# A change to a kernel

A Trainium2 kernel in Tile. Each change is traced through the code before it is run; then its result is given, and at the end why.

## The inputs

From the reference program:

~~~python
D_MODEL = 2048
BATCH = 1
SEQ = 512
DEPTH = 1
CHUNK = 64
N_META = 16
Q_BLOCK = 128
N_BRANCH = 2
BRANCH_WIDTH = D_MODEL // 2
HD_A = 128
H_A = BRANCH_WIDTH // HD_A
KV_A = H_A // 2
ROT_A = HD_A // 4
H_IDX = D_MODEL // 128
D_IDX = 64
ROT_IDX = D_IDX // 4
TOPK_MAX = 256
DK_B = 128
H_B = BRANCH_WIDTH // DK_B
DV_B = BRANCH_WIDTH // H_B
ROPE_THETA = 500000.0
EPS = 1e-6
SPLIT_SIZES = (H_A * HD_A, KV_A * HD_A, KV_A * HD_A, BRANCH_WIDTH,
               H_IDX * D_IDX, D_IDX, H_IDX,
               H_B * DK_B, H_B * DK_B, H_B * DV_B, BRANCH_WIDTH,
               N_BRANCH * D_MODEL)
N_IN = sum(SPLIT_SIZES)
kernel_name = "hybrid_dsa_hgrn2_gated_merge"
_drawn_inputs = setup_inputs
def setup_inputs(seed: int = 0) -> dict:
    key = jax.random.key(seed)
    ks = jax.random.split(key, 12)
    f32 = jnp.float32
    D = D_MODEL
    return {
        "x": jax.random.normal(ks[0], (BATCH, SEQ, D), f32),
        "meta_tokens": jax.random.normal(ks[1], (N_META, D), f32),
        "hgrn_lb_logits": 0.1 * jax.random.normal(ks[2], (DEPTH + 1, H_B * DK_B), f32),
        "norm_g": 1.0 + 0.02 * jax.random.normal(ks[3], (DEPTH, D), f32),
        "w_in": jax.random.normal(ks[4], (DEPTH, D, N_IN), f32) * D ** -0.5,
        "q_norm_g": 1.0 + 0.02 * jax.random.normal(ks[5], (DEPTH, HD_A), f32),
        "k_norm_g": 1.0 + 0.02 * jax.random.normal(ks[6], (DEPTH, HD_A), f32),
        "idx_k_norm_g": 1.0 + 0.02 * jax.random.normal(ks[7], (DEPTH, D_IDX), f32),
        "hgrn_out_norm_g": 1.0 + 0.02 * jax.random.normal(ks[8], (DEPTH, DV_B), f32),
        "w_branch": jax.random.normal(ks[9], (DEPTH, N_BRANCH, BRANCH_WIDTH, D), f32) * BRANCH_WIDTH ** -0.5,
        "w_out": jax.random.normal(ks[10], (DEPTH, D, D), f32) * D ** -0.5,
    }
def setup_inputs(seed=0):
    import zlib
    import numpy as np
    out = dict(_drawn_inputs(seed))
    spreads = {}
    factors = {'meta_tokens': 2.792,
     'hgrn_lb_logits': 8.0,
     'norm_g': 5.187,
     'q_norm_g': 8.0,
     'k_norm_g': 8.0,
     'idx_k_norm_g': 8.0,
     'hgrn_out_norm_g': 8.0}
    for name, (base, spread) in spreads.items():
        noise = np.random.default_rng([zlib.crc32(name.encode()), seed]).standard_normal(out[name].shape)
        drawn = base * np.exp(spread * noise) if base else spread * noise
        out[name] = __import__('jax').numpy.asarray(drawn.astype(out[name].dtype))
    for name, factor in factors.items():
        out[name] = (out[name] * factor).astype(out[name].dtype)
    return out
~~~

## The kernel

This version passes the check below. Parts that the changes do not touch are left out, as marked.

~~~python
from contextlib import ExitStack
import numpy as np
import concourse.bass as bass
import concourse.tile as tile
from concourse import mybir
from concourse._compat import with_exitstack
F32 = mybir.dt.float32
F32R = mybir.dt.float32r
BF16 = mybir.dt.bfloat16
U8 = mybir.dt.uint8
AF = mybir.ActivationFunctionType
OP = mybir.AluOpType
AX = mybir.AxisListType.X
D = 2048
# ... lines 15 to 17 left out
KT = D // 128
# ... lines 19 to 22 left out
C_QA, C_KA, C_VA, C_ZA, C_QI, C_KI, C_QB, C_FB, C_IB, C_ZB, C_G = (
# ... lines 24 to 26 left out
KQ = (144, 272, 400, 528)
WAIT = object()
FIRST = ((0, 2), ("m", 2), (0, 1), ("m", 1), (1, 3), (0, 1), ("m", 1), (1, 1))
NEXT = {(0, 0): (1,), (0, 2): (0, "m", 1), (0, 5): (0, "m", 1), (0, 6): (2,), (0, 7): (2,), (0, 8): (3,),
        (0, 9): (2, 3), (0, 10): (2, 3), (0, 11): (3,), (0, 13): (3,), (0, 15): (2, 3), (1, 2): (2, 3),
        (1, 6): (2,)}
SPLITS = {(0, 3): 2, (0, 4): 3, (1, 9): 4, (1, 12): 5}
LAT = 180.0
# ... lines 35 to 50 stand in the diff
            w = self.wr.get(a.tensor.name)
            if w:
                t = max(t, w[0] + (SAME[eng] if w[1] == eng else LAT))
        for a in outs:
            w = self.ac.get(a.tensor.name)
# ... lines 56 to 61 stand in the diff
            if not w or w[0] < e:
                self.ac[a.tensor.name] = (e, eng)
        for a in outs:
            self.wr[a.tensor.name] = (e, eng)
            self.ac[a.tensor.name] = (e, eng)
        return e + LAT
    @staticmethod
    def n(ap):
# ... lines 70 to 73 left out
    def mm(self, out, lhsT, rhs, start, stop, loose=False):
        n = self.n(rhs)
        if rhs.dtype == F32R:
            c = max(108.0, n * 0.4167 + 2.7)
        else:
            c = max(1.63 * lhsT.shape[1], n * 1.667)
        if loose:
            self.nc.tensor.matmul(out, lhsT, rhs, start=start, stop=stop, skip_group_check=True)
        else:
            self.nc.tensor.matmul(out, lhsT, rhs, start=start, stop=stop)
        return self.at("pe", c, [out], [lhsT, rhs])
    def tr(self, out, in_, ident):
        self.nc.tensor.transpose(out, in_, ident)
        return self.at("pe", 107.0, [out], [in_])
    def act(self, out, in_, f, **kw):
        self.nc.scalar.activation(out, in_, f, **kw)
        outs = [out] + ([kw["accum_out"]] if "accum_out" in kw else [])
        ins = [in_] + [v for v in kw.values() if not isinstance(v, (int, float)) and v is not kw.get("accum_out")]
        return self.at("act", 60 + 0.833 * self.n(in_), outs, ins)
    def tt(self, out, a, b, op):
        self.nc.vector.tensor_tensor(out, a, b, op=op)
        return self.at("dve", 65 + 1.042 * self.n(out), [out], [a, b])
    def ptt(self, out, a, b, op):
# ... lines 97 to 104 left out
    def ts(self, out, a, s1, s2, op0, op1=None):
# ... lines 106 to 124 left out
class Slots:
    def __init__(self, core, pool, tags, shape, space):
        self.core, self.pool, self.shape = core, pool, shape
        self.free = list(tags)
        self.last = {t: (0.0, "pe") for t in tags}
# ... lines 130 to 133 left out
    def get(self, name, dt=F32):
        assert self.free, "out of " + name
        t = min(self.free, key=lambda x: self.last[x][0])
        self.free.remove(t)
        self.peak = max(self.peak, self.total - len(self.free))
        self.k += 1
        a = self.pool.tile(self.shape, dt, name=f"{name}_{self.k}", tag=t)
        nm = a.tensor.name
        self.tag[nm] = t
        self.core.ac[nm] = self.last[t]
        return a
    def put(self, *aps):
        for a in aps:
            nm = a.tensor.name
            t = self.tag.pop(nm)
            self.last[t] = self.core.ac.get(nm, (0.0, "pe"))
            self.free.append(t)
    def add(self, tags):
        self.free += tags
        self.total += len(tags)
        for t in tags:
            self.last[t] = (self.core.clk["pe"], "pe")
@with_exitstack
def hybrid_kernel(ctx, tc, x, meta, vecs, w_in, rows, w_branch, w_out,
# ... lines 158 to 160 left out
    cp = ctx.enter_context(tc.tile_pool(name="consts", bufs=1))
    wp = ctx.enter_context(tc.tile_pool(name="weights", bufs=1))
    sp = ctx.enter_context(tc.tile_pool(name="slots", bufs=1))
    pp = ctx.enter_context(tc.tile_pool(name="psum", bufs=1, space=bass.MemoryType.PSUM))
    E = Core(nc)
    S = Slots(E, sp, [f"s{i}" for i in range(NSLOT)], [128, T], None)
    B1 = Slots(E, pp, [f"b{i}" for i in range(6)], [128, 512], None)
    B2 = Slots(E, pp, ["c0"], [128, 2, 512], None)
    tasks = []
    class Task:
        def __init__(self, gen, prio):
            self.gen, self.prio, self.t, self.done = gen, prio, 0.0, False
        def step(self):
            try:
                r = next(self.gen)
            except StopIteration:
                self.done = True
                tasks.remove(self)
                return True
            if r is WAIT:
                return False
            self.t = r or 0.0
            return True
    def spawn(gen, prio=1):
        t = Task(gen, prio)
        i = len(tasks)
        while i and tasks[i - 1].prio > prio:
            i -= 1
        tasks.insert(i, t)
        return t
    def pump(limit=3000.0):
        moved = True
        while moved:
            moved = False
            for t in list(tasks):
                now = E.clk["pe"]
                lim = limit if t.prio < 5 else min(limit, 1200.0)
                if t.t + MARGIN <= now and E.clk["dve"] < now + lim and E.clk["act"] < now + limit:
                    if not t.done and t.step():
                        moved = True
                        break
    def finish(t):
        z = 0
        while not t.done:
            z += 1
            if z > 3000:
                stuck("finish")
            pump(1e9)
            if t.done:
                break
            nxt = [u for u in tasks if u.t > E.clk["pe"]]
            if nxt:
                E.clk["pe"] = max(E.clk["pe"], min(u.t for u in nxt))
            else:
                any(u.step() for u in list(tasks)) or stuck("fin")
# ... lines 216 to 228 left out
    def slots(name, n=1, dt=F32):
        return [S.get(name, dt) for _ in range(n)]
    def slot(name, dt=F32):
        return S.get(name, dt)
# ... lines 233 to 245 left out
    ident = cp.tile([128, 128], F32, name="ident")
# ... lines 247 to 276 left out
    SEVEN = (("11", "11", "x", 0), ("s3", "t3", "y", 0), ("12", "21", "x", 1), ("s2", "t2", "v", 0),
# ... lines 278 to 281 left out
    class Job:
        def __init__(self, kind, c0, nc_, meta=False, mv=None, kts=KT, done=None, req=None, n=0, pre=None):
            self.kind, self.c0, self.ncols, self.meta, self.kts = kind, c0, nc_, meta, kts
            self.done, self.req, self.n, self.pre = done, req, n, pre
            self.mv = mv
            step = 8
            self.chunks = []
            for k0 in range(0, kts, step):
                ch = {"job": self, "k0": k0, "nk": step, "c0": c0, "ncols": nc_, "i": len(stream)}
                stream.append(ch)
                self.chunks.append(ch)
                ch["prep"] = len(preps_)
                preps_.append(ch)
    class Pair:
        def __init__(self, kind, c0, c1, k0, k1, nk, ncols, n=0, done=None, meta=0):
            self.kind, self.c0, self.n, self.done, self.nk, self.ncols = kind, c0, n, done, nk, ncols
            self.meta, self.pre, self.req = meta, None, None
            self.raw, self.did = {}, set()
            for nm, c, k in (("11", c0, k0), ("21", c1, k0), ("22", c1, k1), ("12", c0, k1)):
                ch = self.raw[nm] = {"job": self, "k0": k, "nk": nk, "c0": c, "ncols": ncols, "i": len(stream)}
                stream.append(ch)
            self.first = self.raw["11"]["i"]
            self.ops = []
            for nm in (x[0] for x in SEVEN):
                op = {"pair": self, "name": nm, "prep": len(preps_)}
                preps_.append(op)
                self.ops.append(op)
    state = {"dma": 0, "split": 0, "held": 0, "lazy": False}
# ... lines 310 to 313 left out
    def load_chunk(ch):
        j, i = ch["job"], ch["i"]
        r = wp.tile([128, 1024], F32, name=f"raw{i}", tag=f"raw{i % NRAW}")
        nk, k0, c0, nc_ = ch["nk"], ch["k0"], ch["c0"], ch["ncols"]
        src = {"br": w_branch[0, j.n], "out": w_out[0]}.get(j.kind, w_in2)
# ... lines 319 to 326 left out
    def split_upto(i):
        while state["split"] <= min(i, len(preps_) - 1):
            k = state["split"]
            ch = preps_[k]
            if "pair" in ch:
                prep_op(k, ch)
            else:
                split_chunk(k, ch)
            state["split"] += 1
    pend = []
    def flush():
        while pend:
            pend.pop(0)()
    def hi_lo(k, src, m, then=None, lazy=False):
        h = wp.tile([128, 1024], F32R, name=f"wh{k}", tag=f"wh{k % NWS}")
        l = wp.tile([128, 1024], F32R, name=f"wl{k}", tag=f"wl{k % NWS}")
        E.act(h[:, :m], src, AF.Copy)
        def lo():
            (E.ptt if k < 6 else E.tt)(l[:, :m], src, h[:, :m].bitcast(F32), OP.subtract)
            if then:
                then()
        if lazy:
            pend.append(lo)
        else:
            lo()
        return h, l
    def split_chunk(k, ch):
        load_upto(ch["i"])
        m = ch["nk"] * ch["ncols"]
        r, nk, n = ch["raw"], ch["nk"], ch["ncols"]
        ch["h"], ch["l"] = [], []
        if k < 4:
            for g in range(2):
# ... lines 360 to 366 stand in the diff
        else:
            h, l = hi_lo(k, r[:, :m], m)
            ch["h"] = [h[:, n * i:n * i + n] for i in range(nk)]
            ch["l"] = [l[:, n * i:n * i + n] for i in range(nk)]
        load_upto(ch["i"] + NRAW)
    def sum_w(pr, nm):
        if nm in pr.did:
            return
        pr.did.add(nm)
        load_upto(pr.first + {"s3": 1, "s2": 2, "s1": 2, "s4": 3}[nm])
        r = {c: ch["raw"] for c, ch in pr.raw.items() if "raw" in ch}
        if nm == "s3":
            E.dma_add(r["21"], r["11"])
        elif nm == "s2":
            E.tt(r["21"], r["21"], r["22"], OP.add)
        elif nm == "s1":
            E.tt(r["11"], r["21"], r["11"], OP.subtract)
        else:
            E.dma_add(r["12"], r["21"])
    STANDS = {"11": "11", "s3": "21", "12": "12", "s2": "21", "s1": "11", "22": "22", "s4": "12"}
    def prep_op(k, op):
        pr, nm = op["pair"], op["name"]
# ... lines 389 to 398 left out
    cvec = cp.tile([128, 35], F32, name="cvec")
# ... lines 400 to 442 left out
    hH, hL = [], []
    def prep(half, kt):
# ... lines 445 to 448 left out
        pb = B1.get("px")
# ... lines 450 to 485 left out
        pb = yield from pair("pki")
# ... lines 487 to 523 left out
        pb = yield from pair("pki")
# ... lines 525 to 530 left out
        for c0, n, v in ((0, 272, pb[:, 0, :272]), (272, 256, pb[:, 1, :256])):
# ... lines 532 to 538 left out
    def idx_task(j, xq):
# ... lines 540 to 548 left out
        st_ = slots("qst", 2, F32R)
        for i, (hi, lo) in enumerate(((slice(0, 64), slice(64, 128)), (slice(64, 128), slice(0, 64)))):
# ... lines 551 to 596 left out
    def topk_task():
        ws = slot("tk")
        for qt in (3, 2, 1, 0):
# ... lines 600 to 603 left out
            src = sc
            for r in range(TOPK // 8):
                E.dve([m8], [src], kq, lambda v: v.max(m8, src))
                e = E.dve([w], [src, m8], kq, lambda v: v.match_replace(w, m8, src, NEG))
                src = w
# ... lines 609 to 615 left out
    mt = cp.tile([128, 256], F32, name="mt")
# ... lines 617 to 643 left out
        pb = yield from bank("pka")
# ... lines 645 to 650 left out
        pb = yield from bank("pka")
# ... lines 652 to 659 left out
        pb = yield from bank("pkm")
# ... lines 661 to 670 left out
    def va_task(g, xv):
# ... lines 672 to 675 left out
        pb = yield from bank("pva")
# ... lines 677 to 680 left out
        st_ = vM[g]
# ... lines 682 to 696 left out
    yd = [[tc.dram_tile([128, 512], F32, name=f"yd{n}_{h}") for h in range(8)] for n in range(2)]
    zd = [tc.dram_tile([128, 512], F32, name=f"zd{h}") for h in range(8)]
    def spill(to, s, e, n=512):
# ... lines 700 to 705 left out
        E.wr[s.tensor.name] = (E.clk["pe"] + 4000.0, "dma")
# ... lines 707 to 726 left out
        while prev and not prev.done or g not in va_tasks or not (ka_tasks[g].done and va_tasks[g].done):
# ... lines 728 to 730 left out
        pb = yield from bank("pqa")
# ... lines 732 to 738 left out
        pb = yield from bank("pqa")
# ... lines 740 to 747 left out
        while not topk_tasks or g not in va_tasks or not all(
                t.done for t in (topk_tasks[0], ka_tasks[g], va_tasks[g], *pv_tasks[:h - 1])):
# ... lines 750 to 791 left out
    pv_tasks = []
# ... lines 793 to 812 left out
        pb, e = yield from turn(3)
# ... lines 814 to 868 left out
    def hgrn_task(h, prev):
# ... lines 870 to 879 left out
        pb = yield from bank("phv")
# ... lines 881 to 890 left out
        pb = yield from bank("phd")
# ... lines 892 to 900 left out
        nxt = 0
# ... lines 902 to 940 left out
        pb = yield from bank("phk")
# ... lines 942 to 951 left out
        pb = yield from bank("phs")
# ... lines 953 to 986 left out
        if h == 7:
            S.put(at)
            B2.put(LB[0])
        yield e
        on_tasks.append(spawn(gate_task(h, on), 1))
    def gate_task(h, on):
        while "z" not in hg[h]:
            yield WAIT
        z = yield from held("z", hg[h]["z"])
        pb = yield from bank("pht")
        for c in range(4):
            e = E.tr(pb[:, 128 * c:128 * c + 128], on[:, 128 * c:128 * c + 128], ident)
        S.put(on)
        yield e
        e = E.stt(z[:, :512], pb, cvec[:, 34:35], z[:, :512], OP.mult, OP.mult)
# ... lines 1002 to 1007 stand in the diff
        E.act(s[:80, 272:528], b[:80, 1, :256], AF.Copy)
        B2.put(b)
        spawn(ki_task(s), 0)
    def d_qi(j):
        def f(b):
            s = slot("xqi")
            E.act(s[:, :512], b, AF.Copy)
            B1.put(b)
            spawn(idx_task(j, s), 1)
        return f
    ka_tasks, va_tasks, qa_tasks, hg_tasks = {}, {}, [], []
    def d_za(h):
        def f(b):
            s = slot("zs")
            E.act(s[:, :512], b, AF.Silu)
            B1.put(b)
            spawn(spill(zd[h], s, E.wr[s.tensor.name][0]), 0)
        return f
    def r_za(h):
        return lambda s: spawn(spill(zd[h], s, E.wr[s.tensor.name][0]), 0)
    def r_ka(g):
        def f(s):
            ka_tasks[g] = spawn(ka_task(g, hold(s)), 1)
        return f
    def r_va(g):
        def f(s):
            va_tasks[g] = spawn(va_task(g, hold(s)), 1)
        return f
    def r_qa(h):
        return lambda s: qa_tasks.append(spawn(qa_task(h, hold(s, 512), qa_tasks[-1] if qa_tasks else None), 1))
    def r_qb(h):
        def f(s):
            if h == 0:
                spawn(lb_task(), 1)
            hg.setdefault(h, {})["q"] = hold(s, 512)
        return f
    def r_fb(h):
        def f(s):
            E.act(s[:, :528], s[:, :528], AF.Identity, scale=lbt[:, h, 1:2], bias=lbt[:, h, 0:1])
            hg.setdefault(h, {})["f"] = hold(s)
        return f
    def r_ib(h):
        def f(s):
            hg[h]["v"] = hold(s)
            hg_tasks.append(spawn(hgrn_task(h, hg_tasks[-1] if hg_tasks else None), 1))
        return f
    def r_zb(h):
        def f(s):
            hg[h]["z"] = hold(s, 512)
# ... lines 1057 to 1063 stand in the diff
    def tops_task():
        lo, hi, f, m = slice(0, 256), slice(256, 512), slice(16, 272), slice(272, 528)
        for k in range(8):
            yield from room(8 - k % 2)
            if k % 2 == 0:
                t3 = slot("t3")
            r1, r2, t1, c = slots("tr", 4)
            d = t3[:, 256 * (k % 2):256 * (k % 2) + 256]
            E.tt(r1[:, :512], hH[k][:, 16:528].bitcast(F32), hL[k][:, 16:528].bitcast(F32), OP.add)
            yield E.tt(r2[:, :512], hH[8 + k][:, 16:528].bitcast(F32), hL[8 + k][:, 16:528].bitcast(F32), OP.add)
            E.tt(t1[:, lo], r1[:, lo], r1[:, hi], OP.subtract)
            E.tt(t1[:, hi], t1[:, lo], r2[:, hi], OP.add)
            E.tt(d, r1[:, hi], r2[:, hi], OP.subtract)
            e = E.tt(c[:, lo], r2[:, lo], t1[:, hi], OP.subtract)
            S.put(r1, r2)
            yield e
            a, b, t4 = slots("tT", 3, F32R)
            E.act(a[:, :512], t1[:, :512], AF.Copy)
            E.act(t4[:, lo], c[:, lo], AF.Copy)
            E.tt(b[:, :512], t1[:, :512], a[:, :512].bitcast(F32), OP.subtract)
            e = E.tt(t4[:, hi], c[:, lo], t4[:, lo].bitcast(F32), OP.subtract)
            S.put(t1, c)
            fm = slice(0, 272)
            TB[k] = {"11m": (hH[k][:, fm], hL[k][:, fm]), "21m": (hH[8 + k][:, fm], hL[8 + k][:, fm]),
                     "11": (hH[k][:, f], hL[k][:, f]), "t3": (hH[k][:, m], hL[k][:, m]),
                     "21": (hH[8 + k][:, f], hL[8 + k][:, f]), "22": (hH[8 + k][:, m], hL[8 + k][:, m]),
                     "t1": (a[:, lo], b[:, lo]), "t2": (a[:, hi], b[:, hi]), "t4": (t4[:, lo], t4[:, hi]),
                     "tiles": (a, b, t4), "t3f": d, "t3s": t3}
            yield e
    def place_t3(k0):
        for k in range(k0, k0 + 4):
            h, l = TB[k]["t3"]
            E.act(h, TB[k]["t3f"], AF.Copy)
            E.tt(l, TB[k]["t3f"], h.bitcast(F32), OP.subtract)
# ... lines 1098 to 1104 stand in the diff
            z += 1
            if z > 3000:
                stuck("slots")
            keep[0] = 0
            pump(1e9)
            if len(S.free) < n:
                E.clk["pe"] += 200
    def lack_bank(n=1):
        z = 0
        while len(B1.free) < n:
            z += 1
            if z > 3000:
                stuck("bank")
            pump(1e9)
            if len(B1.free) < n:
                E.clk["pe"] += 200
    def copy(o, i):
        E.act(o, i, AF.Copy)
# ... lines 1123 to 1125 left out
        E.act(o, i, AF.Tanh, scale=0.5)
    def run_pair(pr, nxt, late, last):
        bk, W, m, t = {}, slice(0, 256), pr.meta, {}
        (f0, d0), (f1, d1) = pr.done
        def c2(b):
            p1 = t["p1"]
            E.tt(p1[:, 256:512], p1[:, W], b, OP.subtract)
            E.tt(p1[:, W], bk["y"][:, W], p1[:, 256:512], OP.subtract)
            B1.put(bk["y"], bk["v"])
        def c11(b):
            lack()
            t["r1"] = slot("r1")
            E.tt(t["r1"][:, 256:512], t["p1"][:, W], b, OP.subtract)
        def c01(b):
            E.tt(t["r1"][:, W], t["p1"][:, W], b, OP.add)
            B1.put(bk["w"])
        def c10(b):
            E.tt(t["r0"][:, m + 256:m + 512], t["p1"][:, 256:512], b, OP.add)
            B1.put(bk["z"])
            S.put(t["p1"])
        combine = {3: c2, 4: c11, 5: c01, 6: c10}
        for i, (wn, tn, bn, on_) in enumerate(SEVEN):
# ... lines 1148 to 1156 left out
            for k in range(8):
                th, tl = TB[k][tn + "m" if wide else tn]
                st_ = k == 0 and not on_
# ... lines 1160 to 1179 left out
            elif i == 2:
                lack()
                t["r0"] = slot("r0")
                f0(t["r0"][:, :256 + m], b)
                B1.put(bk["x"])
                if nxt:
                    sum_w(nxt, "s3")
            if last and i > 4:
                flush()
            if late:
                late.pop(0)()
            if i == 5:
                def fin(s=t["r1"], f=f1, d=d1):
                    if f != copy:
                        f(s[:, :512], s[:, :512])
                    d(s)
                late.append(fin)
            elif i == 6:
                def fin(s=t["r0"], f=f0, d=d0, m=m):
                    if f != copy:
                        f(s[:, m + 256:m + 512], s[:, m + 256:m + 512])
# ... lines 1201 to 1219 stand in the diff
    def load_xq(c):
        for i in range(2):
            for j in range(2):
                q = XQ[c, i, j] = slot("xq")
                nc.scalar.dma_start(q[:, :512].rearrange("p (b n) -> p b n", b=2), quarter(x, c, i, j))
    def store_q(c, i, j):
        q = XQ[c, i, j]
        nc.sync.dma_start(quarter(out, c, i, j), q[:, :512].rearrange("p (b n) -> p b n", b=2))
        S.put(q)
# ... lines 1229 to 1235 stand in the diff
                finish(t)
            if nxt:
                load_xq(nxt.c0)
        q = lambda i, j: XQ[c, i, j][:, al]
        for i, (wn, tn, _, _) in enumerate(SEVEN):
            op = pr.ops[i]
            split_upto(op["prep"] + 2)
            if i == 2:
                od["go"] = True
            ends = nxt is None and i == 6
            for tb, kk in [(tb, kk) for tb in range(2) for kk in range(4)] if ends else \
                    [(tb, kk) for kk in range(4) for tb in range(2)]:
                o = OB[i][:, 256 * tb:256 * tb + 256]
                th, tl = (a[:, 128 * tb:128 * tb + 128] for a in TM[4 * r + kk][tn])
                a, z = r == kk == tb == 0, r == 1 and kk == 3
                E.mm(o, th, op["h"][kk], a, False, loose=True)
                E.mm(o, th, op["l"][kk], False, False, loose=True)
                E.mm(o, tl, op["h"][kk], False, z, loose=True)
                if ends and kk == 3:
                    hv = slice(256 * tb, 256 * tb + 256)
# ... lines 1256 to 1259 left out
            if r == 1 and not ends:
                if i == 0:
                    p1 = od["p1"] = slot("op")
# ... lines 1263 to 1273 left out
                elif i == 5:
                    E.tt(q(1, 0), q(1, 0), b, OP.add)
                    store_q(c, 1, 0)
                elif i == 6:
                    E.tt(q(0, 1), q(0, 1), b, OP.add)
                    store_q(c, 0, 1)
            if i == 0:
                sum_w(pr, "s2")
                sum_w(pr, "s1")
            split_upto(op["prep"] + 3)
            if i == 0:
                sum_w(pr, "s4")
            elif i == 1 and nxt:
                sum_w(nxt, "s3")
            if r == 1:
                if i == 0:
                    E.act(p1[:, al], b, AF.Copy)
                    E.ptt(q(0, 0), q(0, 0), p1[:, al], OP.add)
                elif i == 3:
                    E.ptt(q(1, 1), q(1, 1), od["p1"][:, al], OP.add)
# ... lines 1294 to 1386 stand in the diff
        for ts in (hg_tasks, on_tasks) if n else (qa_tasks, pv_tasks):
            for t in ts:
                finish(t)
        for t in spills[n]:
            finish(t)
    mask_t = []
    nclass0 = 9 + NZA // 2
    jobs = [Job("in", C_KI, 80, True, done=d_kiwi)]
    jobs += [Job("in", C_QI + 128 * j, 128, done=d_qi(j)) for j in range(8)]
    jobs += [Job("in", C_ZA + 128 * j, 128, done=d_za(j)) for j in range(NZA)]
    jobs[3].pre = lambda: t_task.append(spawn(tops_task(), 2))
    jobs[6].pre = lambda: spawn(consts(), 2)
    jobs[nclass0].pre = lambda: mask_t.append(spawn(make_masks(), 5))
    jobs[-1].pre = lambda: sum_w(jobs[ji], "s3")
    nclass = len(jobs)
    gates = [(n, j) for n in ORDER for j in range(0, 16, 2)]
    def gate_pair():
        n, j = gates.pop(0)
        c = C_G + D * n + 128 * j
# ... lines 1406 to 1414 left out
                (C_IB + 128 * h, C_ZB + 128 * h, NM, ((copy, r_ib(h)), (silu, r_zb(h))))]
    order = []
    for h in range(8):
        order += hgrn_pairs(h)
    order += [za_pair(h) for h in range(NZA, 8, 2)]
    for g in range(4):
        order += attn_pairs(g)
    order += [gate_pair() for _ in list(gates)]
# ... lines 1423 to 1434 stand in the diff
        E.mm(o, ch["h"][kk], mh, a, False)
        E.mm(o, ch["h"][kk], ml, False, False)
        E.mm(o, ch["l"][kk], mh, False, z)
    stream[1], stream[2] = stream[2], stream[1]
    preps_[1], preps_[2] = preps_[2], preps_[1]
    load_upto(3)
    load_x(2, nc.sync)
    load_x(3, nc.sync)
    load_upto(NRAW - 1)
# ... lines 1444 to 1459 stand in the diff
    split_upto(1)
    step(0)
    step("m")
    kb, qb = B2.get("pg"), B1.get("pg")
    preps = iter([(i, kt) for i in range(2) for kt in range(KT)][1:])
    def prep_next():
        p = next(preps, None)
        if p:
            prep(*p)
    prep_next()
    for half in range(2):
# ... lines 1471 to 1476 stand in the diff
                    o = kb[:80, half, :n]
                else:
                    c = slice(16 + 256 * half, 272 + 256 * half)
                    o = qb[:, 256 * half:256 * half + 256]
                mm3(o, jobs[ji].chunks[kt // 8], kt % 8, kt, hH[kt][:, c], hL[kt][:, c], kt == 0, kt == KT - 1)
            for b in NEXT.get((half, kt), ()):
                step(b)
            if (half, kt) in SPLITS:
                split_upto(SPLITS[half, kt])
            if (half, kt) == (1, 8):
                load_consts()
    jobs[0].done(kb)
    jobs[1].done(qb)
    S.put(*junk, *early)
    for k in E.clk:
        E.clk[k] = max(E.clk[k], E.clk["pe"]) + (2500.0 if k in ("dve", "act") else 0.0)
    npair, late = 0, []
    first_out = min(i for i, j in enumerate(jobs) if j.kind == "out")
    for ji, job in enumerate(jobs[2:], 3):
        need[0] = 1 + jobs[ji].meta if ji < len(jobs) else 0
        if job.pre:
            job.pre()
        if job.req:
            job.req()
# ... lines 1501 to 1507 stand in the diff
                OB.extend(B1.get("po") for _ in range(6))
                OB.append(B2.get("po")[:, 0])
                load_xq(0)
            nxt = jobs[ji] if ji < len(jobs) else None
            run_out(job, nxt)
            continue
        z = 0
        while len(B1.free) < 1 + job.meta:
            z += 1
            if z > 3000:
                stuck("job")
            pump(1e9)
            if len(B1.free) < 1 + job.meta:
                E.clk["pe"] += 200
        if job.meta:
            b = [B1.get("pg"), B1.get("pg")]
            parts = [(b[c][:, :264], slice(264 * c, 264 * c + 264)) for c in range(2)]
        else:
            b = B1.get("pg")
            parts = [(b[:job.ncols, :], slice(16, 528) if job.kind == "in" else slice(0, 512))]
        if ji == nclass:
            finish(t_task[0])
        for ch in job.chunks:
            split_upto(ch["prep"] + 2)
            for kk_ in range(ch["nk"]):
                kt = ch["k0"] + kk_
                if job.kind == "in":
                    mh, ml = hH[kt], hL[kt]
                else:
                    mh, ml = yH[job.n, kt], yL[job.n, kt]
# ... lines 1538 to 1575 left out
def kernel(**inputs):
# ... lines 1577 to 1583 left out
    data = {
        "x": c(i["x"]), "meta": c(i["meta_tokens"]), "w_in": c(i["w_in"]),
        "w_branch": c(i["w_branch"]), "w_out": c(i["w_out"]),
        "vecs": c(np.concatenate([i["norm_g"].reshape(16, 128), i["hgrn_lb_logits"].reshape(16, 128), i["q_norm_g"], i["k_norm_g"],
                                  i["hgrn_out_norm_g"]], 0)),
        "rows": c(np.concatenate([i["idx_k_norm_g"][0], qg[:32], swap(qg), kg[:32], swap(kg)])[None]),
# ... lines 1590 to 1593 left out
    for name in _INS:
        a = data[name]
        arrays[f"in_{name}_dram"] = a
        args.append(nc.dram_tensor(f"in_{name}_dram", a.shape, mybir.dt.from_np(a.dtype), kind="ExternalInput").ap())
    for k, (shape, dtype) in enumerate(_OUTS):
        dt = mybir.dt.from_np(np.dtype(dtype))
        args.append(nc.dram_tensor(f"out_{k}_dram", shape, dt, kind="ExternalOutput").ap())
# ... lines 1601 to 1604 left out
~~~

## The check

Each version is built for the chip and then run in the instruction-level simulator with its race detector on. The run must end, and the outputs must be finite and agree with the reference within bounds. A version can fail by a data race, a semaphore race, a deadlock, NaN or inf, wrong values, a read of memory that it has not written, or a refusal by the build. The simulator fills memory that was never written with NaN and refuses most reads of bytes that still belong to an earlier tile. Tile gives a tile its slot at its first write; tiles of one tag take their slots in the order in which the code first writes them, while other ready work may be reordered; a deadlock over slots is found when the kernel is built.

## Change 1, to the kernel above

~~~diff
--- before.py
+++ after.py
@@ -35,16 +35,23 @@
 SAME = {"pe": 0.0, "act": 60.0, "dve": 125.0, "pool": 60.0}
 MARGIN = 300.0
 NZA = 4
+FILL = 4
 NSLOT = 71
+KEEP = 3
 ORDER = (1, 0)
+NC_, ND_ = 1, 0
+UNITS = "C0 C1 D0 C2 C3 D1 C4 D2 C5 D3 C6 C7"
+EARLYY = 1
 LIMIT = 2000.0
 ROOMY = 8
+DBG = 0
 class Core:
     def __init__(self, nc):
         self.nc = nc
         self.clk = {"pe": 0.0, "act": 0.0, "dve": 0.0, "pool": 0.0}
         self.wr = {}
         self.ac = {}
+        self.busy = {}
     def at(self, eng, cost, outs, ins):
         t = self.clk[eng]
         for a in ins:
@@ -56,6 +63,7 @@
             if w:
                 t = max(t, w[0] + (0 if w[1] == eng else LAT))
         e = t + cost
+        self.busy[eng] = self.busy.get(eng, 0) + cost
         self.clk[eng] = e
         for a in ins:
             w = self.ac.get(a.tensor.name)
@@ -360,7 +368,7 @@
                 h, l = slot("eh", F32R), slot("el", F32R)
                 w = 4 * n
                 E.act(h[:, :w], r[:, w * g:w * g + w], AF.Copy)
-                (E.ptt if k else E.tt)(l[:, :w], r[:, w * g:w * g + w], h[:, :w].bitcast(F32), OP.subtract)
+                (E.ptt if k > 1 else E.tt)(l[:, :w], r[:, w * g:w * g + w], h[:, :w].bitcast(F32), OP.subtract)
                 early.extend((h, l))
                 ch["h"] += [h[:, n * i:n * i + n] for i in range(4)]
                 ch["l"] += [l[:, n * i:n * i + n] for i in range(4)]
@@ -1002,6 +1010,12 @@
         B1.put(pb)
         spills[1].append(spawn(spill(yd[1][h], z, e), 0))
         yield e
+    def copy_pair(b, name, f=AF.Copy):
+        s = slot(name)
+        for i in range(2):
+            E.act(s[:, 264 * i:264 * i + 264], b[i][:, :264], f)
+        B1.put(*b)
+        return s
     def d_kiwi(b):
         s = slot("kw")
         E.act(s[:80, :272], b[:80, 0, :272], AF.Copy)
@@ -1057,7 +1071,7 @@
         return f
     def r_gate(n, j):
         def f(s):
-            nc.sync.dma_start(gd[n][j], s[:, :512])
+            nc.sync.dma_start(gd[n][j // 2][j % 2], s[:, :512])
             S.put(s)
         return f
     TB = {}
@@ -1098,7 +1112,12 @@
             if k % 2:
                 S.put(TB[k]["t3s"])
     def stuck(why):
-        raise RuntimeError("stuck: " + why)
+        print("STUCK", why, E.clk, "free", len(S.free), len(B1.free), len(B2.free), flush=True)
+        for t in tasks:
+            print("  ", t.gen.__name__, t.prio, t.t, t.gen.gi_frame.f_lineno, {k: v for k, v in t.gen.gi_frame.f_locals.items() if isinstance(v, int)})
+        import collections
+        print(collections.Counter(n.rsplit("_", 1)[0] for n in S.tag), [n for n in B1.tag], [n for n in B2.tag], flush=True)
+        raise SystemExit("stuck")
     def lack(n=1):
         z = 0
         while len(S.free) < n:
@@ -1201,19 +1220,19 @@
                     d(s)
                 late.append(fin)
             if last:
-                if i == 4:
-                    S.put(*hH[:8], *hL[:8], *[t for k in range(8) for t in TB[k]["tiles"][:2]])
-                    finish_y(ORDER[0])
-                    ysplit = split_y(load_y(ORDER[0]), ORDER[0])
+                if i == 1:
+                    S.put(*hH[:8], *hL[:8])
+                    ty_go.append(1)
+                elif i == 2:
+                    load_unit(0)
+                elif i == 4:
+                    S.put(*[t for k in range(8) for t in TB[k]["tiles"][:2]])
                 elif i == 5:
                     S.put(*[TB[k]["tiles"][2] for k in range(8)])
                 elif i == 6:
                     S.put(*hH[8:], *hL[8:])
                     while late:
                         late.pop(0)()
-                if i > 4:
-                    for _ in range((4, 9)[i - 5]):
-                        next(ysplit, None)
     OB, XQ, od = [], {}, {}
     def quarter(t, c, i, j):
         return t[0, 256 * j:256 * j + 256, c + 256 * i:c + 256 * i + 256].rearrange("(b p) n -> p b n", p=128)
@@ -1229,7 +1248,7 @@
     def run_out(pr, nxt):
         c, r, al = pr.c0, pr.n, slice(0, 512)
         if r == 0:
-            for k in range(4):
+            for k in range(2):
                 finish(m_tasks[k])
         else:
             for t in m_tasks:
@@ -1294,93 +1313,255 @@
                     E.ptt(q(0, 1), q(0, 1), u[:, al], OP.add)
                     E.ptt(q(1, 0), q(1, 0), od["p1"][:, al], OP.add)
                     S.put(od["p1"], u)
-    gd = [[tc.dram_tile([128, 512], F32, name=f"gd{n}_{j}") for j in range(16)] for n in range(2)]
+    gd = [[tc.dram_tile([2, 128, 512], F32, name=f"gd{n}_{j}") for j in range(8)] for n in range(2)]
     gate = {}
     def load_gates(n, p):
         g = slots("gate", 2)
         for i in range(2):
-            nc.sync.dma_start(g[i][:, :512], gd[n][p + 8 * i])
+            nc.sync.dma_start(g[i][:, :512], gd[n][p // 2 + 4 * i][p % 2])
             gate[n, p + 8 * i] = g[i]
-    merged, TM = {}, {}
+    def load_fours(d):
+        lack(4)
+        for i in range(2):
+            for j in range(2):
+                g = fours[d, i, j] = slot("gate")
+                nc.sync.dma_start(g[:, :512].rearrange("p (b t) -> p b t", b=2),
+                                  gd[ND_][d + 4 * i][:, :, 256 * j:256 * j + 256].rearrange("b p t -> p b t"))
+    merged, TM, ty_go, fours, units = {}, {}, [], {}, UNITS.split()
     yH, yL = {}, {}
     def load_y(n):
         yr = slots("yr", 8)
         for h in range(8):
-            (nc.sync if n == ORDER[1] else nc.scalar).dma_start(yr[h][:, :512], yd[n][h])
+            nc.scalar.dma_start(yr[h][:, :512], yd[n][h])
         return yr
-    def split_y(src, n):
+    TY = {}
+    def ty_task():
+        while len(pv_tasks) < 8 or not all(t.done for t in pv_tasks):
+            yield WAIT
+        finish_y(ND_)
+        while units[0][0] == "C" and not splits.get("go"):
+            yield WAIT
+        while len(S.free) < 12:
+            yield WAIT
+        yr = load_y(ND_)
+        yield E.clk["pe"] + 5000.0
+        lo, hi, al = slice(0, 256), slice(256, 512), slice(0, 512)
+        st_, o = {}, {k: {} for k in range(4)}
+        def cut(k, nm, src):
+            h, l = o[k][nm] = slots("yH", 2, F32R)
+            E.act(h[:, al], src[:, al], AF.Copy)
+            e = E.tt(l[:, al], src[:, al], h[:, al].bitcast(F32), OP.subtract)
+            S.put(src)
+            return e
+        for k in range(4):
+            while len(S.free) < (2 if ty_go else 7):
+                yield WAIT
+            r1, r2 = yr[k], yr[k + 4]
+            t = st_[k] = slot("mt")
+            if k % 2 == 0:
+                u = slot("mt")
+            st_[k, "u"] = u
+            uv = u[:, 256 * (k % 2):256 * (k % 2) + 256]
+            E.tt(t[:, lo], r1[:, lo], r1[:, hi], OP.subtract)
+            E.tt(r1[:, hi], r1[:, hi], r2[:, hi], OP.subtract)
+            yield E.tt(t[:, hi], t[:, lo], r2[:, hi], OP.add)
+            e = E.tt(uv, r2[:, lo], t[:, hi], OP.subtract)
+            yield e
+        for nm, src in (("a", yr), ("b", yr[4:]), ("c", st_)):
+            for k in range(4):
+                while len(S.free) < (3 if ty_go else 7):
+                    yield WAIT
+                yield cut(k, nm, src[k])
+        for k in range(4):
+            while len(S.free) < 2:
+                yield WAIT
+            h = o[k]["d"] = slot("yH", F32R)
+            uv = st_[k, "u"][:, 256 * (k % 2):256 * (k % 2) + 256]
+            E.act(h[:, lo], uv, AF.Copy)
+            e = E.tt(h[:, hi], uv, h[:, lo].bitcast(F32), OP.subtract)
+            if k % 2:
+                S.put(st_[k, "u"])
+            (ah, al_), (bh, bl), (ch, cl) = (o[k][x] for x in "abc")
+            TY[k] = {"11": (ah[:, lo], al_[:, lo]), "t3": (ah[:, hi], al_[:, hi]),
+                     "21": (bh[:, lo], bl[:, lo]), "22": (bh[:, hi], bl[:, hi]),
+                     "t1": (ch[:, lo], cl[:, lo]), "t2": (ch[:, hi], cl[:, hi]), "t4": (h[:, lo], h[:, hi]),
+                     "tiles": (ah, al_, bh, bl, ch, cl, h)}
+            yield e
+    def y_task(n):
+        if EARLYY:
+            while len(pv_tasks) < 8 or not all(t.done for t in pv_tasks):
+                yield WAIT
+        elif units[0][0] == "C":
+            while not ty_go:
+                yield WAIT
+        finish_y(n)
+        while len(S.free) < 12:
+            yield WAIT
+        src = load_y(n)
+        yield E.clk["pe"] + 5000.0
         for h in range(8):
+            while len(S.free) < (2 if ty_go else 7):
+                yield WAIT
             yH[n, h], yL[n, h] = slot("yH", F32R), slot("yL", F32R)
             E.act(yH[n, h][:, :512], src[h][:, :512], AF.Copy)
             e = E.tt(yL[n, h][:, :512], src[h][:, :512], yH[n, h][:, :512].bitcast(F32), OP.subtract)
             S.put(src[h])
+            if h == 7:
+                splits["go"] = True
             yield e
-    def m_task(k):
-        while len(S.free) < 7 + (k > 3) or k > 5 and not od.get("go"):
+    def m_task(d):
+        while not splits.get("free") or len(S.free) < 12 or (d, "C") not in summed or (d, "D") not in summed:
             yield WAIT
-        r1, r2 = merged[k], merged[k + 8]
-        lo, hi, al = slice(0, 256), slice(256, 512), slice(0, 512)
-        t, u = slots("mt", 2)
-        E.tt(t[:, lo], r1[:, lo], r1[:, hi], OP.subtract)
-        E.tt(r1[:, hi], r1[:, hi], r2[:, hi], OP.subtract)
-        yield E.tt(t[:, hi], t[:, lo], r2[:, hi], OP.add)
-        e = E.tt(u[:, lo], r2[:, lo], t[:, hi], OP.subtract)
+        while d == dlast and not od.get("go"):
+            yield WAIT
+        al = slice(0, 512)
+        u00, u01, u10, u11 = (merged[d, i, j] for i in range(2) for j in range(2))
+        t1, t2, t4 = slots("mt", 3)
+        E.tt(t1[:, al], u00[:, al], u01[:, al], OP.subtract)
+        E.tt(u01[:, al], u01[:, al], u11[:, al], OP.subtract)
+        yield E.tt(t2[:, al], t1[:, al], u11[:, al], OP.add)
+        e = E.tt(t4[:, al], u10[:, al], t2[:, al], OP.subtract)
         yield e
         o = {}
-        for nm, src in (("a", r1), ("b", r2), ("c", t)):
+        for nm, src in (("11", u00), ("t3", u01), ("21", u10), ("t2", t2), ("t1", t1), ("t4", t4), ("22", u11)):
+            while len(S.free) < 2:
+                yield WAIT
             h, l = o[nm] = slots("mh", 2, F32R)
             E.act(h[:, al], src[:, al], AF.Copy)
             e = E.tt(l[:, al], src[:, al], h[:, al].bitcast(F32), OP.subtract)
             S.put(src)
             yield e
-        h = o["d"] = slot("mh", F32R)
-        E.act(h[:, lo], u[:, lo], AF.Copy)
-        e = E.tt(h[:, hi], u[:, lo], h[:, lo].bitcast(F32), OP.subtract)
-        S.put(u)
-        (ah, al_), (bh, bl), (ch, cl) = o["a"], o["b"], o["c"]
-        TM[k] = {"11": (ah[:, lo], al_[:, lo]), "t3": (ah[:, hi], al_[:, hi]),
-                 "21": (bh[:, lo], bl[:, lo]), "22": (bh[:, hi], bl[:, hi]),
-                 "t1": (ch[:, lo], cl[:, lo]), "t2": (ch[:, hi], cl[:, hi]), "t4": (h[:, lo], h[:, hi])}
-        yield e
+        for i in range(2):
+            TM[2 * d + i] = {nm: tuple(x[:, 256 * i:256 * i + 256] for x in hl) for nm, hl in o.items()}
     m_tasks = []
-    def d_br(n, j):
+    summed = set()
+    dlast = int(units[-1][1]) // (2 if units[-1][0] == "C" else 1)
+    def d_br(j):
         def f(b):
-            g = gate[n, j]
-            if n == ORDER[0]:
+            g = gate[NC_, j]
+            d, i, c = j % 8 // 2, j // 8, 256 * (j % 2)
+            if (d, "D") in summed:
                 E.tt(g[:, :512], b, g[:, :512], OP.mult)
-                merged[j] = g
+                B1.put(b)
+                for k in range(2):
+                    u = merged[d, i, k][:, c:c + 256]
+                    E.tt(u, u, g[:, 256 * k:256 * k + 256], OP.add)
             else:
-                E.tt(g[:, :512], b, g[:, :512], OP.mult)
-                E.tt(merged[j][:, :512], merged[j][:, :512], g[:, :512], OP.add)
-                S.put(g)
-                if j > 7:
-                    m_tasks.append(spawn(m_task(j - 8), 5 if j > 13 else 3))
-            B1.put(b)
+                for k in range(2):
+                    if (d, i, k) not in merged:
+                        lack()
+                        merged[d, i, k] = slot("mg")
+                    w = slice(256 * k, 256 * k + 256)
+                    E.tt(merged[d, i, k][:, c:c + 256], b[:, w], g[:, w], OP.mult)
+                B1.put(b)
+            S.put(g)
+            if i and j % 2:
+                summed.add((d, "C"))
             if j == 15:
-                S.put(*[yH[n, h] for h in range(8)], *[yL[n, h] for h in range(8)])
+                S.put(*[yH[NC_, h] for h in range(8)], *[yL[NC_, h] for h in range(8)])
         return f
     t_task = []
     def pre_t():
         t_task.append(spawn(tops_task(), 2))
-    def req_br(n, p):
+    def load_unit(u):
+        if u < len(units):
+            if units[u][0] == "C":
+                lack(2)
+                load_gates(NC_, int(units[u][1]))
+            else:
+                load_fours(int(units[u][1]))
+    def req_br(u, p):
         def f():
             if p == 0:
-                if n == ORDER[1]:
-                    finish(splits[n])
-                else:
-                    load_gates(n, 0)
+                finish(t_yc)
             for i in range(2):
-                g = gate[n, p + 8 * i]
+                g = gate[NC_, p + 8 * i]
                 E.act(g[:, :512], g[:, :512], AF.Sigmoid)
-            if p < 7:
-                load_gates(n, p + 1)
-            elif n == ORDER[0]:
-                load_gates(ORDER[1], 0)
-            if (n, p) == (ORDER[0], 4):
-                finish_y(ORDER[1])
-                yr = load_y(ORDER[1])
-                splits[ORDER[1]] = spawn(split_y(yr, ORDER[1]), 5)
+            load_unit(u + 1)
         return f
+    def run_br(pr, nxt, d, u):
+        bk, t, al = {}, {}, slice(0, 512)
+        def gated(i, j, src):
+            q = fours[d, i, j]
+            g = q[:, al]
+            E.tt(g, src, g, OP.mult)
+            if (d, "C") in summed:
+                u = merged[d, i, j][:, al]
+                E.tt(u, u, g, OP.add)
+                S.put(q)
+            else:
+                merged[d, i, j] = q
+        def c2(b):
+            lack()
+            t["u"] = slot("u")
+            E.tt(t["u"][:, al], t["p1"][:, al], b, OP.subtract)
+            E.tt(t["p1"][:, al], bk["y"], t["u"][:, al], OP.subtract)
+            B1.put(bk["y"], bk["v"])
+        def c11(b):
+            lack()
+            v = slot("u")
+            E.tt(v[:, al], t["p1"][:, al], b, OP.subtract)
+            gated(1, 1, v[:, al])
+            S.put(v)
+        def c01(b):
+            E.tt(t["p1"][:, al], t["p1"][:, al], b, OP.add)
+            gated(1, 0, t["p1"][:, al])
+            B1.put(bk["w"])
+            S.put(t["p1"])
+        def c10(b):
+            E.tt(t["u"][:, al], t["u"][:, al], b, OP.add)
+            gated(0, 1, t["u"][:, al])
+            B1.put(bk["z"])
+            S.put(t["u"])
+        combine = {3: c2, 4: c11, 5: c01, 6: c10}
+        for i, (wn, tn, bn, on_) in enumerate(SEVEN):
+            op = pr.ops[i]
+            split_upto(op["prep"] + 2)
+            if not on_:
+                lack_bank()
+                bk[bn] = B1.get("p" + bn)
+            b = bk[bn]
+            for k in range(4):
+                th, tl = TY[k][tn]
+                for c in range(2):
+                    w = slice(128 * c, 128 * c + 128)
+                    v = b[:, 256 * c:256 * c + 256]
+                    E.mm(v, op["h"][k][:, w], th, k == 0 and c == 0 and not on_, False, loose=True)
+                    E.mm(v, op["h"][k][:, w], tl, False, False, loose=True)
+                    E.mm(v, op["l"][k][:, w], th, False, k == 3, loose=True)
+                if k == 1:
+                    flush()
+                    if i == 0:
+                        sum_w(pr, "s2")
+                        sum_w(pr, "s1")
+                pump(LIMIT)
+            if i in combine:
+                pend.append(lambda f=combine[i], b=b: f(b))
+            elif i == 0:
+                lack()
+                t["p1"] = slot("p1")
+                E.act(t["p1"][:, al], b, AF.Copy)
+            state["lazy"] = True
+            split_upto(op["prep"] + 3)
+            state["lazy"] = False
+            if i == 0:
+                sum_w(pr, "s4")
+                for x in range(2):
+                    for y in range(2):
+                        g = fours[d, x, y][:, al]
+                        E.act(g, g, AF.Sigmoid)
+            elif i == 2:
+                gated(0, 0, b)
+                B1.put(bk["x"])
+                if nxt:
+                    sum_w(nxt, "s3")
+                load_unit(u + 1)
+            if i == 6:
+                pend.append(lambda: summed.add((d, "D")))
+            if d == 3 and i == 6:
+                flush()
+                S.put(*[x for k in range(4) for x in TY[k]["tiles"]])
+                splits["free"] = True
     splits = {}
     spills = [[], []]
     def finish_y(n):
@@ -1423,12 +1604,27 @@
     for c0, c1, meta, done in order:
         jobs.append(Pair("pair", c0, c1, 0, 8, 8, 128, done=done, meta=meta))
     npairs = len(order)
-    for n in ORDER:
-        for p in range(8):
+    ty = [lambda: spawn(y_task(NC_), 3), lambda: spawn(ty_task(), 3)]
+    if units[0][0] == "C":
+        t_yc, t_y = [f() for f in ty]
+    else:
+        t_y, t_yc = [f() for f in ty[::-1]]
+    for u, un in enumerate(units):
+        d = int(un[1])
+        if un[0] == "D":
+            pr = Pair("br", 256 * d, 1024 + 256 * d, 0, 4, 4, 256, n=ND_)
+            pr.unit = u
+            if isinstance(jobs[-1], Job):
+                jobs[-1].pre = lambda pr=pr: sum_w(pr, "s3")
+            jobs.append(pr)
+        else:
             for i in range(2):
-                j = p + 8 * i
-                jobs.append(Job("br", 128 * j, 128, kts=8, n=n, done=d_br(n, j), req=None if i else req_br(n, p)))
-    jobs[-1].pre = lambda: sum_w(jobs[ji], "s3")
+                j = d + 8 * i
+                jobs.append(Job("br", 128 * j, 128, kts=8, n=NC_, done=d_br(j), req=None if i else req_br(u, d)))
+    if isinstance(jobs[-1], Job):
+        jobs[-1].pre = lambda: sum_w(jobs[ji], "s3")
+    for d in range(4):
+        m_tasks.append(spawn(m_task(d), 5 if d == dlast else 3))
     for c in range(4):
         jobs += [Pair("out", 512 * c, 512 * c + 256, 4 * r, 8 + 4 * r, 4, 256, n=r) for r in range(2)]
     def mm3(o, ch, kk, kt, mh, ml, a, z):
@@ -1444,16 +1640,19 @@
     pb = B1.get("pc")
     E.tr(pb[:, :35], vrow, ident[:35, :35])
     pw = B1.get("pw")
-    for i in range(33):
-        E.tr(pw[:, 0:128], ident, ident)
-    B1.put(pw)
-    E.act(cvec, pb[:, :35], AF.Copy)
-    B1.put(pb)
+    def fill(n):
+        for i in range(n):
+            E.tr(pw[:, 0:128], ident, ident)
+    fill(33)
     gens = {b: norm_x(b) for b in (0, 1, 2, 3, "m")}
     def step(b, n=1):
         for _ in range(n):
             next(gens[b], None)
-    for b, n in FIRST:
+    for b, n in FIRST[:4]:
+        step(b, n)
+    E.act(cvec, pb[:, :35], AF.Copy)
+    B1.put(pb)
+    for b, n in FIRST[4:]:
         step(b, n)
     split_upto(0)
     prep(0, 0)
@@ -1471,6 +1670,10 @@
         n = (272, 256)[half]
         for kt in range(KT):
             prep_next()
+            if half == 0 and kt < 3:
+                fill(FILL)
+            elif half == 0 and kt == 3:
+                B1.put(pw)
             for ji in range(2):
                 if ji == 0:
                     c = slice(272 * half, 272 * half + n)
@@ -1501,7 +1704,13 @@
         if job.kind == "pair":
             npair += 1
             last = npair == npairs
-            run_pair(job, None if last else jobs[ji], late, last)
+            if DBG:
+                print("PAIR", npair, job.c0, {k: round(v / 1000, 1) for k, v in E.clk.items()}, "free", len(S.free), "busy", {k: round(v / 1000) for k, v in E.busy.items()}, [t.gen.__name__ + str(t.gen.gi_frame.f_lineno) for t in tasks], flush=True)
+            run_pair(job, jobs[ji] if isinstance(jobs[ji], Pair) else None, late, last)
+            continue
+        if job.kind == "br" and isinstance(job, Pair):
+            finish(t_y)
+            run_br(job, jobs[ji] if isinstance(jobs[ji], Pair) else None, job.c0 // 256, job.unit)
             continue
         if job.kind == "out":
             if ji - 1 == first_out:
~~~

### Trace

1. The diff, its main hunks.
 - Constants FILL, KEEP, NC_=1, ND_=0, UNITS, EARLYY, DBG=0; `Core.busy` is bookkeeping.
 - `split_chunk`: for k=1 the low split moves from `E.ptt` to `E.tt`.
 - `copy_pair` is new; no printed line calls it.
 - `r_gate`, `gd`, `load_gates`, `load_fours`: gate spills move to DRAM tiles `[2, 128, 512]`, eight per branch.
 - `stuck` prints and raises SystemExit.
 - `run_pair`: the releases at the last pair move, and `ty_go` and `load_unit(0)` are added.
 - `ty_task`, `y_task`: tasks replacing `split_y`.
 - `m_task`, `d_br`, `req_br`, `run_br`: the merge is rebuilt around `merged[d, i, k]` and `summed`.
 - The job list follows UNITS. The warm-up transposes on bank `pw` become `fill`. The main loop dispatches `run_br`.

2. Gate layout. Writer: `gd[n][j // 2][j % 2]`. Reader: `gd[n][p // 2 + 4 * i][p % 2]` under the key j = p + 8i. For p=5, i=1, j=13: the writer uses [6][1], the reader 2+4=6 and 1. These agree. `load_fours(d)` reads `gd[0][d + 4 * i][:, :, 256 * j:...]` as "b p t -> p b t", so fours[d,i,j] holds gate blocks 2(d+4i)+b in columns 256b.., for token half j. The permutation is on the DRAM side and the SBUF side keeps partitions in dim 0, as the Trainium skill's DMA page requires. Closed.

3. Warm-up. `fill(33)` writes `pw[:, 0:128]`; `fill(FILL)` runs at half 0, kt 0..2, and `B1.put(pw)` at kt 3, after the last write. `cvec` is now written after FIRST[:4] and before FIRST[4:]. `norm_x`, whose body is left out, might read `cvec` in the first four steps. The Trainium skill does not say, and the unseen body cannot be judged; `prep(0, 0)` still comes after. Left as unseen.

4. `E.tt` in place of `E.ptt` at k=1: SBUF operands, F32 inputs and F32R output, the same call used for k=0 in the same line. It is a VectorE tensor_tensor. Legal.

5. Can `finish_y` inside a generator re-enter that generator? `y_task` reaches `finish_y(1)` only after all pv tasks are done. If some hg, on or spill task were unfinished, `finish` would call `pump`, which could step the same task and raise "generator already executing". `gate_task` appends its spill at priority 0 before `yield e`, so that spill precedes its owner in the task list. The hgrn pairs also come before the attention pairs. The pv bodies are left out. Possible, not shown.

6. The unit sequence. `UNITS = "C0 C1 D0 C2 C3 D1 C4 D2 C5 D3 C6 C7"`. A unit Cp makes jobs j=p and j=p+8 with `done=d_br(j)`, where `d = j % 8 // 2`, so C0,C1 belong to d=0, C2,C3 to d=1, C4,C5 to d=2 and C6,C7 to d=3. A unit Dd is a pair on columns 256d and 1024+256d. Both contribute to `merged[d, i, k]`.

7. First trip, d=0. C0, j=0: (0,"D") is not in `summed`, so the else branch makes `merged[0,0,k]` and writes columns 0:256 with `b*g`. j=8 does this for i=1. C1 writes columns 256:512, and at j=9 (`i and j % 2`) adds (0,"C"). D0 then finds (0,"C"), so `gated` runs `E.tt(u, u, g, OP.add)` on tiles whose 512 columns are all written. Right. d=1 is the same: C2, C3, D1.

8. Last trip, d=3. D3 runs before C6 and C7: (3,"C") is absent, so `merged[3,i,j] = q`. D3 ends with `flush()` because d==3, which adds (3,"D"). C6 and C7 then take the add branch, over a complete tile. Right.

9. Middle trip, d=2: does the split pair C4, D2, C5 keep both parts? C4, j=4 and j=12: (2,"D") is absent, so four tiles `slot("mg")` are made and columns 0:256 are written. At j=12, `j % 2` is 0, so (2,"C") is not added. Next D2 runs `gated`:
 `if (d, "C") in summed: ... else: merged[d, i, j] = q`.
 (2,"C") is absent, so the dictionary entry is replaced by the gate tile holding only D2's product. C4's tile is no longer referred to anywhere, is never added and is never put. The four `mg` slots stay held.

10. Could a later line add C4's product back? C5 has c=256*(5%2)=256, so it touches columns 256:512 only. The gate tiles of C4 were put by `S.put(g)`. `m_task(2)` reads `merged[2, i, j]`, now the replaced tiles. No printed line holds the old handles. So for output features 512..639 (i=0) and 1536..1663 (i=1), branch NC_=1's gated contribution is missing for all 512 tokens. That is 256 of 2048 features fed into w_out, so every output element lacks part of its sum; far beyond rounding.

11. The order of the deferred additions. At i=6 `pend.append(lambda: summed.add((d, "D")))` waits for a `flush`. Units C5's `d_br` needs (2,"D"); printed `flush` calls are in `run_br` at k==1, in `run_pair`, and for d==3. The rest of the Job loop is left out. If it does not flush, C5 would take the else branch and multiply over columns 256:512, losing D2's part as well; and the lazy low half of D2's op "11", deferred by `split_upto(op["prep"] + 3)` at D1's i=6 (C4's two chunks, then that op), would be read in D2's k=0 before the flush at k=1. That would be a read of unwritten bytes. Whether it flushes is not printed, so this stays possible only.

12. Slots. The leak is four of `NSLOT` 71. At the end, TM takes 14 per d, 56 in all, plus up to eight XQ, one or two for `op`/`u`, and four leaked: about 69. The last `m_task` starts with 42+4+4+4=54 held, leaving 17, above its threshold of 12. Slots added elsewhere are unseen, so no stall follows from the leak.

13. PSUM in `run_br`: `k == 0 and c == 0 and not on_` gives one start per bank, and c=1's first write finds clear bits and overwrites, as the Trainium skill's PSUM page states for disjoint columns. All of it is one 2 KiB bank: columns 0:256 and 256:512. Closed.

14. Weighing. The certain fault is step 9: on every schedule the D2 tiles replace C4's, and the values remain finite, as every byte of the substituted tiles is written. Steps 5 and 11 could stop the run earlier but hang on unprinted lines. The forecast is a finished run with finite outputs that disagree with the reference.

Verdict before the run: it gives wrong values (chance of passing: 6 in 100).

### Result

The version read memory that it had not written, or went out of bounds.

~~~text
RuntimeError: Attempt to read data for sbuf tensor wl344_15478 (id: 1672) accessed memory that's potentially conflicting with
  - wl341_15376 (line 350, id: 1661)
~~~

## Trying a fix

Step 11's possible read is the fault: `wl344` is D2's op "11", deferred at D1's i=6, while `wl341`, D1's "s4", still owns the bytes. `run_br` must flush before returning, which also publishes (d, "D"). Step 9's replaced tiles are a second fault, mended in `gated`.

~~~diff
--- before.py
+++ after.py
@@ -1491,4 +1491,8 @@
                 S.put(q)
             else:
+                if (d, i, j) in merged:
+                    m = merged[d, i, j]
+                    E.tt(q[:, :256], q[:, :256], m[:, :256], OP.add)
+                    S.put(m)
                 merged[d, i, j] = q
         def c2(b):
@@ -1558,5 +1562,6 @@
                 load_unit(u + 1)
             if i == 6:
-                pend.append(lambda: summed.add((d, "D")))
+                flush()
+                summed.add((d, "D"))
             if d == 3 and i == 6:
                 flush()
~~~

Each D unit now writes its deferred low half before the next unit, and C5 sees (2, "D") and adds. D2 takes C4's finished columns 0:256 into its own tile and returns four slots, so the held count only falls. D3 had no earlier partial tile. The remaining risk is a fault in the later units or `run_out`, which the failed run had not reached, or in the unprinted Job loop. Chance of passing: 80 in 100.

The patched version passed the check.

The pass confirms that the queue must drain before D2's first read. The patch cures that fault: D's queued work now runs at D's own end, where before it waited, past the C unit, for the next D unit's first flush. A flush before D2's first matmul would mend `wl344`, but C5's check would still come too early. "Each D unit now writes its deferred low half" is too wide: D1 and D2 alone queue one across their end. The `gated` hunk was not tested alone, and the patched version was not run on a chip.

## Why change 1 failed

The rule, from the task's check and the message, is that for most reads, this matmul operand's among them, a tile must be written before its first read in code order. Before the change every branch unit was a `Job`, and `split_chunk` calls `hi_lo(k, r[:, :m], m)` without lazy, so no low half was queued across branch units. That `prep_op` queues the low half lazily and that the Job loop does not drain it rests on left-out lines; the message and the passing patch agree with both. A chip would likely multiply by the stale low half left in those bytes (not run).

The trace in hindsight. Step 11 had the mechanism but left it as "possible only", and step 14 ranked step 9 first as certain. Step 14 did not follow the issue order: op "11" is read at D2's i=0, while `gated` first replaces `merged` at i == 2, so the read is met first. Printed lines pointed against a flush in the Job loop: `run_pair` drains by hand with `if last and i > 4:`, and `run_br` with `if d == 3 and i == 6:`, needed so that C6 sees (3,"D").

Step 9's lost C4 product, and step 11's C5 overwriting D2's columns, follow from the code for three of the four tiles, but no run shows them. The fourth, `merged[2, 0, 1]`, is spared when the Job loop does not flush: D2's `c10` is still queued while C5 runs, and by the time D3 flushes it (2,"C") is in `summed`, so `gated` adds to C4's and C5's tile. Steps 9 and 14 are therefore too wide in saying that the D2 tiles replace C4's on every schedule, and so is step 10 in saying that features 512..639 lose the product for all 512 tokens; three `mg` slots would leak, not the four of steps 9 and 12. Once the flush stands at i == 6, `c10` too runs before C5, so all four tiles need the addition that the patched version makes in `gated`.

To carry over. When units of work are reordered around a deferred write, number the preparations and check that each deferred write has been issued before the first read of what it writes, in whichever later unit that read stands; here it stood two units on, past C4.
